# A change to a kernel

A Trainium2 kernel in raw Bass. Each change is traced through the code before it is run; then its result is given, and at the end why.

## The inputs

From the reference program:

~~~python
D_MODEL = 1024
BATCH = 1
SEQ = 1024
DEPTH = 1
CHUNK = 64
RET_HEADS = 8
RET_DQK = 64
RET_DV = 128
SB_HEADS = 8
SB_DH = 64
SB_BLOCK = 128
D_FF = 4 * D_MODEL
ROPE_BASE = 10000.0
EPS = 1e-6
RET_QK = RET_HEADS * RET_DQK
RET_V = RET_HEADS * RET_DV
SB_W = SB_HEADS * SB_DH
IN_SPLITS = (RET_QK, RET_QK, RET_V, RET_V, SB_W, SB_W, SB_W, D_MODEL, D_MODEL)
D_IN = 2 * RET_QK + 2 * RET_V + 3 * SB_W + 2 * D_MODEL
kernel_name = "hybrid_retention_stickbreaking_block"
_drawn_inputs = setup_inputs
def setup_inputs(seed: int = 0) -> dict:
    key = jax.random.key(seed)
    ks = jax.random.split(key, 18)
    nrm = jax.random.normal
    f32 = jnp.float32
    x = nrm(ks[0], (BATCH, SEQ, D_MODEL), f32)
    c = nrm(ks[1], (BATCH, D_MODEL), f32)
    offset = jax.random.randint(ks[2], (BATCH, 1), 0, 256, dtype=jnp.int32) * CHUNK
    positions = (offset + jnp.arange(SEQ, dtype=jnp.int32)[None, :]).astype(jnp.int32)
    ada_w = nrm(ks[3], (DEPTH, D_MODEL, 6 * D_MODEL), f32) * D_MODEL ** -0.5
    ada_b = 0.01 * nrm(ks[4], (DEPTH, 6 * D_MODEL), f32)
    pre_mix_g = 1.0 + 0.02 * nrm(ks[5], (DEPTH, D_MODEL), f32)
    post_mix_g = 1.0 + 0.02 * nrm(ks[6], (DEPTH, D_MODEL), f32)
    pre_ffn_g = 1.0 + 0.02 * nrm(ks[7], (DEPTH, D_MODEL), f32)
    post_ffn_g = 1.0 + 0.02 * nrm(ks[8], (DEPTH, D_MODEL), f32)
    w_in = nrm(ks[9], (DEPTH, D_MODEL, D_IN), f32) * D_MODEL ** -0.5
    ret_gn_g = 1.0 + 0.02 * nrm(ks[10], (DEPTH, RET_V), f32)
    w_ret_branch = nrm(ks[11], (DEPTH, RET_V, D_MODEL), f32) * RET_V ** -0.5
    w_sb_branch = nrm(ks[12], (DEPTH, SB_W, D_MODEL), f32) * SB_W ** -0.5
    w_out = nrm(ks[13], (DEPTH, D_MODEL, D_MODEL), f32) * D_MODEL ** -0.5
    w_ff1 = nrm(ks[14], (DEPTH, D_MODEL, D_FF), f32) * D_MODEL ** -0.5
    w_ff2 = nrm(ks[15], (DEPTH, D_FF, D_MODEL), f32) * D_FF ** -0.5
    return {"x": x, "c": c, "positions": positions, "ada_w": ada_w, "ada_b": ada_b,
            "pre_mix_g": pre_mix_g, "post_mix_g": post_mix_g, "pre_ffn_g": pre_ffn_g,
            "post_ffn_g": post_ffn_g, "w_in": w_in, "ret_gn_g": ret_gn_g,
            "w_ret_branch": w_ret_branch, "w_sb_branch": w_sb_branch, "w_out": w_out,
            "w_ff1": w_ff1, "w_ff2": w_ff2}
def setup_inputs(seed=0):
    import zlib
    import numpy as np
    out = dict(_drawn_inputs(seed))
    spreads = {}
    factors = {'ada_b': 3.199,
     'pre_mix_g': 3.441,
     'post_mix_g': 4.805,
     'pre_ffn_g': 53.121,
     'post_ffn_g': 81.11,
     'ret_gn_g': 60.729}
    for name, (base, spread) in spreads.items():
        noise = np.random.default_rng([zlib.crc32(name.encode()), seed]).standard_normal(out[name].shape)
        drawn = base * np.exp(spread * noise) if base else spread * noise
        out[name] = __import__('jax').numpy.asarray(drawn.astype(out[name].dtype))
    for name, factor in factors.items():
        out[name] = (out[name] * factor).astype(out[name].dtype)
    return out
~~~

## The kernel

This version passes the check below. Parts that the changes do not touch are left out, as marked.

~~~python
import math
from contextlib import ExitStack
import numpy as np
import concourse.bass as bass
from concourse import mybir
P = 128
D = 1024
S = 1024
T = S // P
KC = D // P
HALF = 512
CHUNK = 64
RET_HEADS, RET_DK, RET_DV = 8, 64, 128
SB_HEADS, SB_DH = 8, 64
D_FF = 4 * D
EPS = 1e-6
IN_SPLITS = (512, 512, 1024, 1024, 512, 512, 512, D, D)
PIECE = 2048
RAW = PIECE // 2
STICK_G, STICK_TILES = 2, 16
GATE_G, GATE_TILES = 2, 16
RET_G, RET_TILES = 4, 20
# ... lines 23 to 30 left out
PC_FF = PC_OUT + OUT_G
PIECES = PC_FF + 4 * FF_G
TL_STICK = 1
TL_GATE = TL_STICK + STICK_G * STICK_TILES
TL_RET = TL_GATE + GATE_G * GATE_TILES
# ... lines 36 to 38 left out
EA_STICK = 16
EA_GATE = EA_STICK + 16 * STICK_G
EA_RET = EA_GATE + 8 * GATE_G
EA_MERGE = EA_RET + 8 * RET_G
EA_OUT = EA_MERGE + 4 * MERGE_G
EA_FF = EA_OUT + OUT_TILES * OUT_G
EV_GATE = 0
EV_RET = EV_GATE + 8 * GATE_G
EV_MERGE = EV_RET + 12 * RET_G
EV_FF = EV_MERGE + 4 * MERGE_G
ADA_V = 8
RAW_STICK = 0
RAW_STICK_IT = 6 + 2 * ADA_V
RAW_GATE = RAW_STICK + STICK_G * RAW_STICK_IT
RAW_RET = RAW_GATE + 6 * GATE_G
RAW_MERGE = RAW_RET + 6 * RET_G
RAW_OUT = RAW_MERGE + 4 * MERGE_G
RAW_FF = RAW_OUT + 2 * OUT_G
# ... lines 57 to 62 stand in the diff
    def __init__(self, eng, sem):
        self.eng, self.sem, self.n, self.add = eng, sem, 0, None
    def __call__(self, instruction):
        self.n += 1
        instruction.then_inc(self.sem, 1)
        self.eng.wait_ge(self.sem, self.n if self.add is None else self.add + self.n)
    def enter(self, it, per):
        self.add, self.first, self.per = it * per, self.n, per
# ... lines 71 to 77 stand in the diff
    ctx = ExitStack()
    with ctx:
        def sem(name):
            return ctx.enter_context(nc.semaphore(name))
        def sb(name, shape, dt, c=ctx):
            return c.enter_context(nc.sbuf_tensor(name, shape, dt))
        w_hi = sb("w_hi", [P, 2, PIECE], f32r)
        w_lo = sb("w_lo", [P, 2, PIECE], f32r)
        raw = sb("raw", [P, 2, RAW], f32)
        id_f = sb("id_f", [P, P], f32)
# ... lines 88 to 91 left out
        ones = sb("ones", [P, 1], f32)
# ... lines 93 to 95 left out
        with ExitStack() as c:
            a_hi = sb("a_hi", [P, KC, S], f32r, c)
            a_lo = sb("a_lo", [P, KC, S], f32r, c)
# ... lines 99 to 108 left out
        with ExitStack() as c:
# ... lines 110 to 116 left out
            msk_f = sb("msk_f", [P, P], f32, c)
            scale1 = sb("scale1", [P, KC], f32, c)
            shift1 = sb("shift1", [P, KC], f32, c)
        with ExitStack() as c:
# ... lines 121 to 135 stand in the diff
            with ExitStack() as c2:
                m1s = sb("m1s", [P, KC, S], f32, c2)
        with ExitStack() as c:
            r_hi = sb("r_hi", [P, KC, S], f32r, c)
            r_lo = sb("r_lo", [P, KC, S], f32r, c)
            with ExitStack() as c2:
                qk = sb("qk", [P, T, 256], f32, c2)
# ... lines 143 to 161 left out
        ps = ctx.enter_context(nc.psum_tensor("ps", [P, 8, HALF], f32))
        pg = ps[:, 0:4, :]
        px = ps[:, 4:8, :]
        o_banks = ps[:, 3:5, 0:RET_DV]
        s_banks = ps[:, 5:7, 0:P]
        kv_bank = ps[:, 7, 0:2 * RET_DV]
# ... lines 168 to 173 stand in the diff
        w_split = sem("w_split")
        gemm_done = sem("gemm_done")
        ev_act, ev_dve = sem("ev_act"), sem("ev_dve")
        ada_sum = sem("ada_sum")
        ada_acc = sem("ada_acc")
        ada_mm, ada_ev, mods_out = sem("ada_mm"), sem("ada_ev"), sem("mods_out")
        act_own, dve_own = sem("act_own"), sem("dve_own")
# ... lines 181 to 186 stand in the diff
        m1_out, m1_in, cols_in, cols_ready = sem("m1_out"), sem("m1_in"), sem("cols_in"), sem("cols_ready")
        dp_in, rot_done, qk_tr, qkT_ready = [sem("dp_in0"), sem("dp_in1")], sem("rot_done"), sem("qk_tr"), sem("qkT_ready")
        kdec_done, s_done, st_ready, kv_done = sem("kdec_done"), sem("s_done"), sem("st_ready"), sem("kv_done")
        state_done, o_done, o_copied = sem("state_done"), sem("o_done"), sem("o_copied")
        rvar_ready, rroot_done, rnorm_done = sem("rvar_ready"), sem("rroot_done"), sem("rnorm_done")
# ... lines 192 to 203 left out
        def _(sp):
            def load(src, slot, after):
                if after is not None:
                    sp.wait_ge(*after)
                sp.dma_start(raw[:, slot, :], src).then_inc(raw_full[slot], 16)
# ... lines 209 to 216 left out
            sp.dma_start(xs[:, 4:8, :], xv[:, 4:8, :]).then_inc(x_in1, 16)
            for n in range(ADA_V):
                sp.dma_start(ada_s[:, 2 * n:2 * n + 2, :],
                             ada[2 * n:2 * n + 2, :, :].rearrange("k p n -> p k n")).then_inc(ada_in[n], 16)
            load(wstream[2, :, :], 0, (w_split, 2))
            load(wstream[3, :, :], 1, (w_split, 4))
# ... lines 223 to 241 stand in the diff
                         (w_split, 4 * n + 2 * slot - 2))
            ov = out.rearrange("(t p) d -> p t d", p=P)
            for t in range(T):
                sp.wait_ge(fin_ready, t + 1)
                sp.dma_start(ov[:, t, :], y[:, t, :]).then_inc(out_done, 16)
            sp.wait_ge(out_done, 16 * T)
        @block.gpsimd
        def _(pool):
            def piece(n, use, slot, free):
                if free is not None:
                    pool.wait_ge(gemm_done, free)
                for h in range(2):
                    part = slice(h * RAW, (h + 1) * RAW)
                    pool.wait_ge(raw_full[h], 16 * use)
                    nc.gpsimd.tensor_tensor(w_hi[:, slot, part], raw[:, h, :], zero[:, 0:1].broadcast_to([P, RAW]), ALU.add).then_inc(w_split, 1)
                    pool.wait_ge(w_split, 4 * n + 2 * h + 1)
                    nc.gpsimd.tensor_tensor(w_lo[:, slot, part], raw[:, h, :], w_hi[:, slot, part].bitcast(f32),
# ... lines 259 to 269 stand in the diff
                    piece(PC_RET + 6 * g + j, RAW_RET // 2 + 6 * g + j + 1, slot,
                          TL_RET + 2 * RET_TILES * g + free)
            with pool.Fori(0, MERGE_G) as g:
                for j, slot, free in ((0, 0, -4), (1, 1, 0)):
# ... lines 274 to 282 left out
        def _(pe):
            def tile(outp, lhs, rhs, chunks, sem=gemm_done):
                for k in range(chunks):
# ... lines 286 to 288 left out
                    last = nc.tensor.matmul(outp, ll, rh, start=False, stop=(k == chunks - 1))
                last.then_inc(sem, 1)
            def piece_T(n, slot, xh, xl, free, banks=pg, chunks=KC, cols=256, order=TT, sem=gemm_done):
                pe.wait_ge(w_split, 4 * n + 4)
                for j, (m, th) in enumerate(order):
                    if free(j) is not None:
                        pe.wait_ge(*free(j))
                    tile(banks[:, j % 4, :],
                         lambda k: tuple(w[:, slot, k * cols + m * P:k * cols + (m + 1) * P] for w in (w_hi, w_lo)),
                         lambda k: (xh[:, k, th * HALF:(th + 1) * HALF], xl[:, k, th * HALF:(th + 1) * HALF]),
                         chunks, sem)
            def piece_N(n, slot, xh, xl, free, chunks=KC, cols=256, after=None, tiles=range(T)):
                pe.wait_ge(w_split, 4 * n + 4)
                for t in tiles:
                    if free(t) is not None:
                        pe.wait_ge(*free(t))
                    tile(pg[:, t % 4, 0:cols],
                         lambda k: (xh[:, k, t * P:(t + 1) * P], xl[:, k, t * P:(t + 1) * P]),
                         lambda k: tuple(w[:, slot, k * cols:(k + 1) * cols] for w in (w_hi, w_lo)),
                         chunks)
                    if after:
                        after(t)
            pe.sem_inc(gemm_done, 1)
            pe.wait_ge(smalls_in, 64)
            def x_transposed(u):
                th, c = divmod(u, KC)
                pe.wait_ge(n1_x, 4 * (th + 1))
                bank, left = norm_bank(u)
                if left:
                    pe.wait_ge(ev_act, left)
                for q in range(4):
                    last = nc.tensor.transpose(bank[:, q * P:(q + 1) * P],
                                               xs[:, 4 * th + q, c * P:(c + 1) * P], id_f[:, :])
                last.then_inc(n1_tr, 1)
            for u in range(7):
                x_transposed(u)
# ... lines 325 to 391 stand in the diff
                piece_T(n, g % 2, a_hi, a_lo, lambda j: (ev_dve, ev - 3 + j) if g else None)
                piece_T(n + 1, 1 - g % 2, a_hi, a_lo, lambda j: (ev_act, ea + j + 1))
                piece_T(n + 2, g % 2, sbt_hi, sbt_lo, lambda j: (ev_act, ea + j + 5) if j < 4 else (ev_dve, ev + j - 3),
                        chunks=4, cols=HALF, order=tuple((m, th) for m in range(4) for th in range(2)))
            def ret_group(g, sub, it):
                ea, ev = EA_RET + 8 * g, EV_RET + 12 * g
                n = PC_RET + 3 * g
                def qk_transposed(i):
# ... lines 400 to 402 left out
                    for m in range(2):
                        last = nc.tensor.transpose(px[:, i % 2, m * P:(m + 1) * P], qk[:, i, m * P:(m + 1) * P], id_f[:, :])
# ... lines 405 to 408 left out
                def scores(i):
                    pe.wait_ge(qkT_ready, 8 * g + (8 if i == 0 else i + 1))
                    for h in range(2):
                        last = nc.tensor.matmul(s_banks[:, h, :], qkT[64 * h:64 * h + 64, i, P:2 * P],
                                                qkT[64 * h:64 * h + 64, i, 0:P], start=True, stop=True)
                    last.then_inc(s_done, 1)
# ... lines 415 to 517 left out
        def _(act):
# ... lines 519 to 533 left out
            for u in range(16):
                c = u % KC
                act.wait_ge(n1_tr, u + 1)
                if u >= 2:
                    act.wait_ge(n1_split, 2 * (u - 1))
                nc.scalar.activation(hf[:, u % 2, :], norm_bank(u)[0], ACT.Identity, bias=shift1[:, c:c + 1],
# ... lines 540 to 574 stand in the diff
            for g in range(GATE_G):
                for j in range(8):
                    m, th = TT[j % 4]
                    act.wait_ge(gemm_done, TL_GATE + GATE_TILES * g + j + 1)
                    nc.scalar.activation(m1s[:, 4 * g + 2 * (j // 4) + m, th * HALF:(th + 1) * HALF],
                                         pg[:, j % 4, :], ACT.Sigmoid).then_inc(ev_act, 1)
            act.wait_ge(ev_dve, 8 * GATE_G)
            act.dma_start(m1_dram[:, :, :], m1s[:, :, :]).then_inc(m1_out, 16)
            def ret_group(g, sub):
                act.dma_start(dp[:, sub, :, :], dprime[ds(g, 1), :, :, :].rearrange("a p h n -> (a p) h n")).then_inc(dp_in[sub], 16)
                tl = TL_RET + RET_TILES * g
# ... lines 586 to 698 left out
        def _(dve):
            own = Steps(dve, dve_own)
            V = nc.vector
            dve.sem_inc(gl_mm, 2)
            dve.sem_inc(ff_lo, 2)
# ... lines 704 to 711 stand in the diff
            own(V.tensor_copy(pos_f[:, :], pos_i[:, :]))
# ... lines 713 to 726 stand in the diff
                own(V.reciprocal(tiny[:, 24 + a:28 + a], tiny[:, 16 + a:20 + a]))
                for i in range(a, a + 4):
                    V.tensor_scalar(xs[:, i, :], xs[:, i, :], tiny[:, 24 + i:25 + i], None, ALU.mult).then_inc(n1_x, 1)
            norm_x(0)
            for i in range(T):
                last = V.tensor_scalar(ang[:, i, :], sm[:, C_FREQ:C_FREQ + 32], pos_f[:, i:i + 1], None, ALU.mult)
# ... lines 733 to 737 left out
            for bits in (6, 15, 24, 40):
                part = math.floor(rest * 2.0 ** bits) / 2.0 ** bits if bits < 40 else float(np.float32(rest))
                rest -= part
                own(V.scalar_tensor_tensor(ang[:, :, :], angk[:, :, :], -part, ang[:, :, :], ALU.mult, ALU.add))
            pi = float(np.nextafter(np.float32(math.pi), np.float32(0)))
            V.tensor_scalar(ang[:, :, :], ang[:, :, :], pi, -pi, ALU.min, ALU.max).then_inc(ang_ready, 1)
            dve.wait_ge(ang_ready, 1)
            V.scalar_tensor_tensor(angk[:, :, :], ang[:, :, :], -1.0, ang[:, :, :], ALU.mult, ALU.max).then_inc(ang_ready, 1)
# ... lines 746 to 752 stand in the diff
                    V.tensor_scalar(sums, ada_s[:, n, :], silu_c[:, 0:1], None, ALU.mult).then_inc(ada_sum, 1)
                else:
                    dve.wait_ge(ada_sum, n)
                    V.scalar_tensor_tensor(sums, ada_s[:, n, :], silu_c[:, k:k + 1], sums, ALU.mult, ALU.add).then_inc(ada_sum, 1)
            dve.wait_ge(ada_mm, 2)
            own(V.tensor_tensor(scale1[:, :], px[:, 3, 0:KC], sm[:, C_ADAB + 8:C_ADAB + 16], ALU.add))
            V.scalar_tensor_tensor(scale1[:, :], scale1[:, :], 1.0, sm[:, C_PREMIX:C_PREMIX + KC], ALU.add, ALU.mult).then_inc(ada_ev, 1)
            V.tensor_tensor(shift1[:, :], px[:, 3, KC:2 * KC], sm[:, C_ADAB:C_ADAB + 8], ALU.add).then_inc(ada_ev, 1)
            for u in range(16):
                th, c = divmod(u, KC)
                cols = slice(th * HALF, (th + 1) * HALF)
                dve.wait_ge(ev_act, u + 1)
# ... lines 765 to 811 stand in the diff
            V.tensor_tensor(shift2[:, :], shift2[:, :], sm[:, C_ADAB + 24:C_ADAB + 32], ALU.add).then_inc(cols_ready, 1)
            for g in range(GATE_G):
                for j in range(8):
                    m, th = divmod(j, 2)
                    dst = m1s[:, 4 * g + m, th * HALF:(th + 1) * HALF]
# ... lines 817 to 819 left out
            def ret_group(g, sub, it):
                tl, ev = TL_RET + RET_TILES * g, EV_RET + 12 * g
                def psum4(i):
                    return pg[:, i % 4, 0:256].rearrange("p (a h d) -> p a h d", a=4, h=2)
                for i in range(T):
                    dve.wait_ge(gemm_done, tl + i + 1)
                    dst = qk[:, i, :].rearrange("p (a h d) -> p a h d", a=4, h=2)
# ... lines 827 to 894 left out
                def low(u):
                    th, h = divmod(u, 2)
                    cols = slice(th * HALF, (th + 1) * HALF)
                    dve.wait_ge(r_hi_done, 4 * g + u + 1)
                    hi, lo = (t[:, ds(2 * g + h, 1), cols].rearrange("p a n -> p (a n)") for t in (r_hi, r_lo))
                    V.tensor_tensor(lo, wide[:, u % 2, :], hi.bitcast(f32), ALU.subtract).then_inc(r_lo_done, 1)
# ... lines 901 to 988 left out
            def ff_group(g):
# ... lines 990 to 994 left out
                for j in range(16):
                    d, t = divmod(j, 8)
                    dst = y[:, t, d * HALF:(d + 1) * HALF]
# ... lines 998 to 1006 left out
def weight_pieces(w_in, w_ret, w_sb, w_out, w_ff1, w_ff2):
    at = dict(zip(("qr", "kr", "vr", "gr", "qs", "ks", "vs", "ar", "as"), np.cumsum((0,) + IN_SPLITS[:-1])))
    def tall(w, *cols):
        block = np.concatenate([w[:, a:a + n] for a, n in cols], axis=1)
        return block.reshape(KC, P, 256).transpose(1, 0, 2).reshape(P, PIECE)
    def flat(w, row, col):
# ... lines 1013 to 1019 stand in the diff
        ps += [tall(w_in, (at["qr"] + 128 * g, 128), (at["kr"] + 128 * g, 128)),
               tall(w_in, (at["vr"] + 256 * g, 256)), tall(w_in, (at["gr"] + 256 * g, 256))]
    for g in range(MERGE_G):
        ps += [tall(w_in, (at["ar"] + 256 * g, 256)), tall(w_ret, (256 * g, 256))]
# ... lines 1024 to 1043 left out
def kernel(x, c, positions, ada_w, ada_b, pre_mix_g, post_mix_g, pre_ffn_g, post_ffn_g,
# ... lines 1045 to 1047 left out
    A = lambda a: np.asarray(a)
    cols = lambda v: np.asarray(v).reshape(-1, P).T
# ... lines 1050 to 1052 left out
    smalls = np.concatenate([cols(A(c)[0]), cols(A(pre_mix_g)[0]), cols(A(pre_ffn_g)[0])] + [cols(ab[v]) for v in range(6)]
                            + [cols(A(ret_gn_g)[0]), kdec, row2, row, chunk, freq], axis=1)
    aw = A(ada_w)[0].reshape(KC, P, 6, D).transpose(2, 0, 1, 3)
    n = np.arange(P)
# ... lines 1057 to 1063 stand in the diff
        "maskd": np.where(n[None, :] < n[:, None], 0.0, -1e30).astype(np.float32),
        "dprime": dp,
        "adab": ab,
        "postg": np.stack([A(post_mix_g)[0], A(post_ffn_g)[0]]),
# ... lines 1068 to 1077 left out
~~~

## The check

Each version is built for the chip and then run in the instruction-level simulator with its race detector on. The run must end, and the outputs must be finite and agree with the reference within bounds. A version can fail by a data race, a semaphore race, a deadlock, NaN or inf, wrong values, a read of memory that it has not written, or a refusal by the build. The simulator fills memory that was never written with NaN and refuses most reads of bytes that still belong to an earlier tile.

## Change 1, to the kernel above

~~~diff
--- before.py
+++ after.py
@@ -57,6 +57,10 @@
 C_C, C_PREMIX, C_PREFFN, C_ADAB, C_GN = 0, 8, 16, 24, 72
 C_KDEC, C_ROW2, C_ROW, C_CHUNK, C_FREQ, C_END = 80, 88, 96, 104, 108, 140
 MIX = [(c, slice(0, S)) for c in range(6)] + [(c, slice(th * HALF, (th + 1) * HALF)) for th in range(2) for c in (6, 7)]
+STICK_TILE = ([("q", 0, 0), ("k", 0, 1)] + [("v", t, (2 + t) % 4) for t in range(4)] +
+              [("q", 1, 1), ("k", 1, 3)] + [("v", t, 1 + 2 * (t % 2)) for t in range(4, 8)] +
+              [("q", 0, 0), ("k", 0, 1), ("q", 1, 1), ("k", 1, 3)])
+STICK_BESIDE = ({1: 6, 3: 7, 4: 8, 5: 9, 6: 10, 7: 11}, {3: 14, 7: 15})
 ADA_ORDER = (1, 0, 2, 4, 3, 5)
 TT = ((0, 0), (1, 0), (0, 1), (1, 1))
 class Steps:
@@ -71,7 +75,7 @@
     def leave(self, turns):
         assert self.n - self.first == self.per, (self.n - self.first, self.per)
         self.n, self.add = self.first + turns * self.per, None
-def build_block(nc, x, wstream, ada, smalls, pos, ident, maskd, dprime, adab, postg, out, m1_dram, mods, x2_dram):
+def build_block(nc, x, wstream, ada, ada_rows, smalls, pos, ident, maskd, dprime, adab, postg, out, m1_dram, mods, x2_dram):
     f32, f32r, bf16, i32 = mybir.dt.float32, mybir.dt.float32r, mybir.dt.bfloat16, mybir.dt.int32
     ALU, ACT = mybir.AluOpType, mybir.ActivationFunctionType
     ds = bass.ds
@@ -121,15 +125,14 @@
             sbt_hi = sb("sbt_hi", [P, 4, S], f32r, c)
             sbt_lo = sb("sbt_lo", [P, 4, S], f32r, c)
             with ExitStack() as c2:
-                qT = sb("qT", [P, 2, S], f32, c2)
-                kT = sb("kT", [P, 2, S], f32, c2)
+                qk_hi = sb("qk_hi", [P, 2, S], f32r, c2)
+                qk_lo = sb("qk_lo", [P, 2, S], f32r, c2)
                 vs = sb("vs", [P, T, 256], f32, c2)
+                aT = sb("aT", [P, 2, S], f32, c2)
                 sg = sb("sg", [P, 2, S], f32, c2)
-                pr = sb("pr", [P, 2, S + 8], f32, c2)
-                uu = sb("uu", [P, S], f32, c2)
-                aT = sb("aT", [P, 2, S], f32, c2)
-                on = sb("on", [P, 256], f32, c2)
-                acc = sb("acc", [P, D], f32, c2)
+                uu = sb("uu", [P, 2, S + 8], f32, c2)
+                on = sb("on", [P, P], f32, c2)
+                acc = sb("acc", [P, HALF], f32, c2)
                 silu_c = sb("silu_c", [P, KC], f32, c2)
                 id_b = sb("id_b", [P, P], bf16, c2)
                 msk_b = sb("msk_b", [P, P], bf16, c2)
@@ -168,6 +171,9 @@
         def norm_bank(u):
             bank = u if u < 7 else 0 if u == 7 else 2 + (u - 8) % 5
             return ps[:, bank, :], 0 if u < 7 else 1 if u == 7 else u - 5 if u < 13 else u - 4
+        def at_bank(u):
+            first = u % 2 if u < 8 else 0
+            return px[:, first:2, :].rearrange("p a n -> p (a n)")
         smalls_in, x_in0, x_in1, c_ready = sem("smalls_in"), sem("x_in0"), sem("x_in1"), sem("c_ready")
         raw_full = [sem("raw_full0"), sem("raw_full1")]
         zero_set = sem("zero_set")
@@ -181,6 +187,7 @@
         ang_ready, trig_done = sem("ang_ready"), sem("trig_done")
         n1_root, n1_x, n1_tr, n1_split = sem("n1_root"), sem("n1_x"), sem("n1_tr"), sem("n1_split")
         ada_in = [sem(f"ada_in{n}") for n in range(ADA_V)]
+        qk_low, ada_half = sem("qk_low"), sem("ada_half")
         z_done, sg_done, scan_done, a_done = sem("z_done"), sem("sg_done"), sem("scan_done"), sem("a_done")
         at_tr, at_ready, av_done = sem("at_tr"), sem("at_ready"), sem("av_done")
         on_ready, on_tr, sbt_ready = sem("on_ready"), sem("on_tr"), sem("sbt_ready")
@@ -223,19 +230,32 @@
             with sp.Fori(0, STICK_G) as g:
                 def weight(j, after):
                     load(wstream[ds(6 * g + j, 1), :, :].rearrange("a p n -> (a p) n"), j % 2, after)
-                for j in (4, 5):
-                    weight(j, (w_split, 12 * g + 2 * j - 2))
-                for v in range(2):
-                    for k in range(ADA_V):
-                        n = ADA_V * v + k
-                        src = ada[ds(2 * ADA_V * (g + 1) + n, 1), :, :].rearrange("a p n -> (a p) n")
-                        after = (w_split, 12 * g + 10 + 2 * n) if n < 2 else (ada_acc, 2 * ADA_V * g + n - 1)
-                        load(src, n % 2, after)
-                    if v == 1:
-                        for j in range(6, 10):
-                            weight(j, (ada_acc, 2 * ADA_V * g + 2 * ADA_V - 7 + j) if j < 8 else (w_split, 12 * g + 2 * j - 2))
-                    sp.wait_ge(ada_ev, 4 * g + 2 * v + 2 + 2)
-                    sp.dma_start(mods[ds(2 * g + v, 1), :], acc[0:1, :]).then_inc(mods_out, 16)
+                def ada_half_in(m, after):
+                    load(ada_rows[ds(16 * g + m, 1), :, :].rearrange("a p n -> (a p) n"), m % 2, after)
+                def row_out(sub, hv):
+                    sp.wait_ge(ada_ev, 2 + 4 * g + 2 * sub + hv + 1)
+                    sp.dma_start(mods[ds(2 * g + sub, 1), hv * HALF:(hv + 1) * HALF], acc[0:1, :]).then_inc(mods_out, 16)
+                weight(4, (w_split, 12 * g + 6))
+                weight(5, (w_split, 12 * g + 8))
+                for m in range(16):
+                    sub, n = divmod(m, 8)
+                    if m == 12:
+                        for j in (6, 7):
+                            weight(j, (ada_acc, 16 * g + 5 + j))
+                    if m < 2:
+                        after = (w_split, 12 * g + 10 + 2 * m)
+                    elif m in (12, 13):
+                        after = (w_split, 12 * g + 14 + 2 * (m - 12))
+                    else:
+                        after = (ada_acc, 16 * g + m - 1)
+                    ada_half_in(m, after)
+                    if n == 5:
+                        row_out(sub, 0)
+                    if m == 9:
+                        row_out(0, 1)
+                for j in (8, 9):
+                    weight(j, (ada_acc, 16 * g + 7 + j))
+                row_out(1, 1)
             with sp.Fori(PC_GATE + 2, PIECES) as n:
                 for slot in range(2):
                     load(wstream[ds(2 * n + slot, 1), :, :].rearrange("a p n -> (a p) n"), slot,
@@ -259,11 +279,12 @@
                                             ALU.subtract).then_inc(w_split, 1)
             nc.gpsimd.memset(zero[:, :], 0.0).then_inc(zero_set, 1)
             pool.wait_ge(zero_set, 1)
+            piece(0, 1, 0, TL_STICK)
+            piece(1, 2, 1, TL_STICK)
             with pool.Fori(0, STICK_G) as g:
-                for j, slot, free in ((0, 0, 0), (1, 1, 0), (2, 0, 4)):
-                    piece(3 * g + j, RAW_STICK // 2 + (RAW_STICK_IT // 2) * g + j + 1, slot,
-                          TL_STICK + STICK_TILES * g + free)
-            for j, free in enumerate((0, 0, 4, 8, 16, 20)):
+                for j, use, slot, free in ((2, 3, 0, 8), (3, 10, 0, 16), (4, 13, 1, 12)):
+                    piece(3 * g + j, (RAW_STICK_IT // 2) * g + use, slot, TL_STICK + STICK_TILES * g + free)
+            for j, free in ((2, 4), (3, 8), (4, 16), (5, 20)):
                 piece(PC_GATE + j, RAW_GATE // 2 + j + 1, j % 2, TL_GATE + free)
             with pool.Fori(0, RET_G // 2) as g:
                 for j, slot, free in ((0, 0, 0), (1, 1, 0), (2, 0, 8), (3, 1, 16), (4, 0, 20), (5, 1, 28)):
@@ -325,67 +346,119 @@
             for v in range(2):
                 pe.wait_ge(ada_sum, ADA_V * (v + 1))
                 for c in range(KC):
-                    last = nc.tensor.matmul(px[:, 3, v * KC + c:v * KC + c + 1], (acc, uu)[v][:, c * P:(c + 1) * P],
+                    last = nc.tensor.matmul(px[:, 3, v * KC + c:v * KC + c + 1], sg[:, v, c * P:(c + 1) * P],
                                             ones[:, 0:1], start=True, stop=True)
                 last.then_inc(ada_mm, 1)
             for u in range(7, 16):
                 x_transposed(u)
+            def passes(outp, hi, lo, r_hi_, r_lo_, start, stop):
+                nc.tensor.matmul(outp, hi, r_hi_, start=start, stop=False)
+                nc.tensor.matmul(outp, hi, r_lo_, start=False, stop=False)
+                return nc.tensor.matmul(outp, lo, r_hi_, start=False, stop=stop)
+            def stick_pair(g, sub):
+                G, base = 2 * g + sub, 32 * g + 16 * sub
+                def scores(s):
+                    i, h = divmod(s, 2)
+                    if s == 8:
+                        pe.wait_ge(qk_low, 8 * g + 4 * sub + 4)
+                        if sub == 0:
+                            pe.wait_ge(ev_act, EA_STICK + 16 * g + 12)
+                    w, rows_ = (i + 1) * P, slice(64 * h, 64 * h + 64)
+                    if s >= 2:
+                        pe.wait_ge(sg_done, 2 * base + 2 * (s - 1))
+                    for o in range(0, w, HALF):
+                        n = min(HALF, w - o)
+                        bank = pg[:, 2 * h + o // HALF, :]
+                        passes(bank[:, 0:n], *(t[rows_, 0, i * P:(i + 1) * P] for t in (qk_hi, qk_lo)),
+                               *(t[rows_, 1, o:o + n] for t in (qk_hi, qk_lo)), True, o + n < w)
+                    nc.tensor.matmul(bank[:, n - P:n], id_b[:, :], msk_b[:, :], start=False, stop=True).then_inc(z_done, 1)
+                def weights_transposed(u):
+                    i, first = u // 2, (u % 2 if u < 8 else 0)
+                    pe.wait_ge(a_done, base + u + 1)
+                    if u >= 8:
+                        pe.wait_ge(at_ready, base + u)
+                    elif u >= 2:
+                        pe.wait_ge(at_ready, base + u - 1)
+                    for b in range(i + 1):
+                        last = nc.tensor.transpose(px[:, first + b // 4, (b % 4) * P:(b % 4 + 1) * P],
+                                                   sg[:, u % 2, b * P:(b + 1) * P], id_f[:, :])
+                    last.then_inc(at_tr, 1)
+                def times_v(u):
+                    i, h = divmod(u, 2)
+                    pe.wait_ge(at_ready, base + u + 1)
+                    if h == 0 and i:
+                        pe.wait_ge(on_ready, 8 * G + i)
+                    e = slice((2 * sub + h) * SB_DH, (2 * sub + h + 1) * SB_DH)
+                    for b in range(i + 1):
+                        last = nc.tensor.matmul(px[:, 2, h * SB_DH:(h + 1) * SB_DH], aT[:, u % 2, b * P:(b + 1) * P],
+                                                vs[:, b, e], start=(b == 0), stop=(b == i))
+                    if h == 1:
+                        last.then_inc(av_done, 1)
+                def ada_row(hv):
+                    pe.wait_ge(ada_acc, 8 * G + 4 * (hv + 1))
+                    nc.tensor.matmul(px[0:1, 3, :], ones[:, 0:1], acc[:, :], start=True, stop=True).then_inc(ada_mm, 1)
+                def beside(s, part):
+                    if sub == 1 or s < 4:
+                        per = 4 if sub == 0 else 2
+                        j, first = (6, 14)[sub] + per * s // KC, per * s % KC + per // 2 * part
+                        stick_tile(g, j, first, first + per // 2)
+                    else:
+                        stick_tile(g, 8 + s - 4, 4 * part, 4 * part + 4)
+                for s in range(16 + 5):
+                    if s < 16:
+                        scores(s)
+                    if s < 8:
+                        beside(s, 0)
+                    if 2 <= s < 18:
+                        weights_transposed(s - 2)
+                    if s < 8:
+                        beside(s, 1)
+                    if 3 <= s < 19:
+                        times_v(s - 3)
+                    if s == 5:
+                        ada_row(0)
+                    if s >= 6 and s % 2 == 0:
+                        i = s // 2 - 3
+                        pe.wait_ge(on_ready, 8 * G + i + 1)
+                        if i == 0:
+                            pe.wait_ge(ada_ev, 2 + 2 * G + 1)
+                        else:
+                            pe.wait_ge(sbt_ready, 16 * G + 2 * i)
+                        nc.tensor.transpose(px[:, 3, 0:P], on[:, :], id_f[:, :]).then_inc(on_tr, 1)
+                pe.wait_ge(sbt_ready, 16 * G + 16)
+                ada_row(1)
+            def stick_tile(g, j, k0=0, k1=KC):
+                kind, tok, bank = STICK_TILE[j]
+                piece = 1 if kind == "v" else 0 if j < 12 else 2
+                slot, ea, low = piece % 2, EA_STICK + 16 * g, 8 * g
+                if k0 == 0:
+                    if j in (0, 2, 12):
+                        pe.wait_ge(w_split, 4 * (3 * g + piece) + 4)
+                    if j in (0, 6):
+                        pe.wait_ge(n1_split, 16 if j == 0 else 32)
+                    left = {4: (qk_low, low + 1), 5: (qk_low, low + 2), 6: (ev_act, ea + 6), 7: (ev_act, ea + 4), 8: (qk_low, low + 3),
+                            9: (qk_low, low + 4), 10: (ev_act, ea + 9), 11: (ev_act, ea + 10), 14: (qk_low, low + 6)}.get(j)
+                    if left:
+                        pe.wait_ge(*left)
+                for k in range(k0, k1):
+                    if kind == "v":
+                        l, r_ = ((a[:, k, tok * P:(tok + 1) * P] for a in (a_hi, a_lo)), (w[:, slot, k * 256:(k + 1) * 256] for w in (w_hi, w_lo)))
+                    else:
+                        m = "qk".index(kind)
+                        l, r_ = ((w[:, slot, k * 256 + m * P:k * 256 + (m + 1) * P] for w in (w_hi, w_lo)),
+                                 (a[:, k, tok * HALF:(tok + 1) * HALF] for a in (a_hi, a_lo)))
+                    last = passes(pg[:, bank, 0:256 if kind == "v" else HALF], *l, *r_, k == 0, k == KC - 1)
+                if k1 == KC:
+                    last.then_inc(gemm_done, 1)
             with pe.Fori(0, STICK_G) as g:
-                ea = EA_STICK + 16 * g
-                piece_T(3 * g, 0, a_hi, a_lo, lambda j: (n1_split, 16 * (j // 2 + 1)))
-                piece_T(3 * g + 1, 1, a_hi, a_lo, lambda j: (ev_act, ea + j + 1))
-                piece_N(3 * g + 2, 0, a_hi, a_lo, lambda j: (ev_act, ea + j + 5))
-                pe.wait_ge(ev_act, ea + 16)
-                for s in range(32 + 5):
-                    if s < 32:
-                        i, h = divmod(s, 4)
-                        w, rows_ = (i + 1) * P, slice(64 * (h % 2), 64 * (h % 2) + 64)
-                        if s >= 2:
-                            pe.wait_ge(sg_done, 64 * g + 2 * (s - 1))
-                        for o in range(0, w, HALF):
-                            n = min(HALF, w - o)
-                            bank = pg[:, 2 * (s % 2) + o // HALF, :]
-                            nc.tensor.matmul(bank[:, 0:n], qT[rows_, h // 2, i * P:(i + 1) * P],
-                                             kT[rows_, h // 2, o:o + n], start=True, stop=(o + n < w))
-                        nc.tensor.matmul(bank[:, n - P:n], id_b[:, :], msk_b[:, :],
-                                         start=False, stop=True).then_inc(z_done, 1)
-                    if 2 <= s < 34:
-                        u = s - 2
-                        pe.wait_ge(a_done, 32 * g + u + 1)
-                        if u:
-                            pe.wait_ge(at_ready, 32 * g + u)
-                        for b in range(u // 4 + 1):
-                            last = nc.tensor.transpose(px[:, b // 4, (b % 4) * P:(b % 4 + 1) * P],
-                                                       sg[:, u % 2, b * P:(b + 1) * P], id_f[:, :])
-                        last.then_inc(at_tr, 1)
-                    if 3 <= s < 35:
-                        u = s - 3
-                        i, h = divmod(u, 4)
-                        pe.wait_ge(at_ready, 32 * g + u + 1)
-                        if h == 0 and i:
-                            pe.wait_ge(on_ready, 8 * g + i)
-                        for b in range(i + 1):
-                            last = nc.tensor.matmul(px[:, 2, h * SB_DH:(h + 1) * SB_DH], aT[:, u % 2, b * P:(b + 1) * P],
-                                                    vs[:, b, h * SB_DH:(h + 1) * SB_DH], start=(b == 0), stop=(b == i))
-                        if h == 3:
-                            last.then_inc(av_done, 1)
-                    if s >= 8 and s % 4 == 0:
-                        i = s // 4 - 2
-                        pe.wait_ge(on_ready, 8 * g + i + 1)
-                        if i in (1, 2, 5, 6):
-                            pe.wait_ge(ada_ev, 4 * g + 2 + {1: 1, 2: 2, 5: 3, 6: 4}[i])
-                        if i:
-                            pe.wait_ge(sbt_ready, 16 * g + 2 * i)
-                        for m in range(2):
-                            last = nc.tensor.transpose(px[:, 3, m * P:(m + 1) * P], on[:, m * P:(m + 1) * P], id_f[:, :])
-                        last.then_inc(on_tr, 1)
-                    if s in (10, 14, 26, 30):
-                        v, half = divmod((10, 14, 26, 30).index(s), 2)
-                        pe.wait_ge(ada_acc, 2 * ADA_V * g + ADA_V * (v + 1))
-                        pe.wait_ge(sbt_ready, 16 * g + 2 * ((s - 8) // 4 + 1))
-                        nc.tensor.matmul(px[0:1, 3, :], ones[:, 0:1], acc[:, half * HALF:(half + 1) * HALF],
-                                         start=True, stop=True).then_inc(ada_mm, 1)
-                pe.wait_ge(sbt_ready, 16 * g + 16)
+                for j in range(6):
+                    stick_tile(g, j)
+                pe.wait_ge(ev_act, EA_STICK + 16 * g + 6)
+                stick_pair(g, 0)
+                stick_tile(g, 12)
+                stick_tile(g, 13)
+                pe.wait_ge(qk_low, 8 * g + 6)
+                stick_pair(g, 1)
             for g in range(GATE_G):
                 ea, ev = EA_GATE + 8 * g, EV_GATE + 8 * g
                 n = PC_GATE + 3 * g
@@ -540,35 +613,38 @@
                                      scale=scale1[:, c:c + 1]).then_inc(ev_act, 1)
             act.wait_ge(n1_split, 32)
             with act.Fori(0, STICK_G) as g:
-                tl, ea = TL_STICK + STICK_TILES * g, EA_STICK + 16 * g
-                for j in range(16):
-                    act.wait_ge(gemm_done, tl + j + 1)
-                    m, th = TT[j % 4]
-                    if j < 4:
-                        nc.scalar.activation(qT[:, m, th * HALF:(th + 1) * HALF], pg[:, j % 4, :], ACT.Copy,
-                                             scale=SB_DH ** -0.5).then_inc(ev_act, 1)
-                    elif j < 8:
-                        nc.scalar.activation(kT[:, m, th * HALF:(th + 1) * HALF], pg[:, j % 4, :], ACT.Copy).then_inc(ev_act, 1)
+                def high(j):
+                    act.wait_ge(gemm_done, TL_STICK + STICK_TILES * g + j + 1)
+                    kind, tok, bank = STICK_TILE[j]
+                    if kind == "v":
+                        nc.scalar.activation(vs[:, tok, :], pg[:, bank, 0:256], ACT.Copy).then_inc(ev_act, 1)
                     else:
-                        nc.scalar.activation(vs[:, j - 8, :], pg[:, j % 4, 0:256], ACT.Copy).then_inc(ev_act, 1)
-                for s in range(34):
-                    if s < 32:
-                        w, b = (s // 4 + 1) * P, s % 2
-                        z = pg[:, 2 * b:2 * b + 2, :].rearrange("p a n -> p (a n)")[:, 0:w]
-                        act.wait_ge(z_done, 32 * g + s + 1)
+                        nc.scalar.activation(qk_hi[:, "qk".index(kind), tok * HALF:(tok + 1) * HALF], pg[:, bank, :], ACT.Copy,
+                                             scale=SB_DH ** -0.5 if kind == "q" else 1.0).then_inc(ev_act, 1)
+                def pair(base, beside):
+                    for s in range(18):
+                        if s < 16:
+                            w, b = (s // 2 + 1) * P, s % 2
+                            z = pg[:, 2 * b:2 * b + 2, :].rearrange("p a n -> p (a n)")[:, 0:w]
+                            act.wait_ge(z_done, base + s + 1)
+                            if s >= 2:
+                                act.wait_ge(at_tr, base + s - 1)
+                            nc.scalar.activation(sg[:, b, 0:w], z, ACT.Sigmoid).then_inc(sg_done, 1)
+                            nc.scalar.activation(uu[:, b, S - w:S], z, ACT.Sigmoid, scale=-1.0).then_inc(sg_done, 1)
                         if s >= 2:
-                            act.wait_ge(at_tr, 32 * g + s - 1)
-                        nc.scalar.activation(sg[:, b, 0:w], z, ACT.Sigmoid).then_inc(sg_done, 1)
-                        if s:
-                            act.wait_ge(scan_done, 32 * g + s)
-                        nc.scalar.activation(uu[:, 0:w], z, ACT.Sigmoid, scale=-1.0).then_inc(sg_done, 1)
-                    if s >= 2:
-                        u = s - 2
-                        w = (u // 4 + 1) * P
-                        act.wait_ge(at_tr, 32 * g + u + 1)
-                        nc.scalar.activation(aT[:, u % 2, 0:w], px[:, 0:2, :].rearrange("p a n -> p (a n)")[:, 0:w],
-                                             ACT.Copy).then_inc(at_ready, 1)
-            act.wait_ge(mods_out, 16 * 4)
+                            u = s - 2
+                            w = (u // 2 + 1) * P
+                            act.wait_ge(at_tr, base + u + 1)
+                            nc.scalar.activation(aT[:, u % 2, 0:w], at_bank(u)[:, 0:w], ACT.Copy).then_inc(at_ready, 1)
+                        if s in beside:
+                            high(beside[s])
+                for j in range(6):
+                    high(j)
+                pair(32 * g, STICK_BESIDE[0])
+                for j in (12, 13):
+                    high(j)
+                pair(32 * g + 16, STICK_BESIDE[1])
+            act.wait_ge(mods_out, 16 * 8)
             with nc.allow_non_contiguous_dma(reason="two short vectors, one value per partition"):
                 act.dma_start(scale2[:, :], mods[1, :].rearrange("(c p) -> p c", p=P)).then_inc(cols_in, 16)
                 act.dma_start(shift2[:, :], mods[2, :].rearrange("(c p) -> p c", p=P)).then_inc(cols_in, 16)
@@ -704,8 +780,8 @@
             V.memset(ones[:, :], 1.0)
             V.memset(tiny[:, 90:91], math.pi / 2)
             V.memset(tiny[:, 91:92], EPS)
-            V.memset(pr[:, 0, S:S + 8], 1.0)
-            own(V.memset(pr[:, 1, S:S + 8], 1.0))
+            V.memset(uu[:, 0, S:S + 8], 1.0)
+            own(V.memset(uu[:, 1, S:S + 8], 1.0))
             dve.wait_ge(smalls_in, 64)
             V.tensor_copy(id_b[:, :], id_f[:, :])
             own(V.tensor_copy(msk_b[:, :], msk_f[:, :]))
@@ -713,14 +789,6 @@
             dve.wait_ge(c_ready, 1)
             V.tensor_tensor(silu_c[:, :], silu_c[:, :], sm[:, C_C:C_C + KC], ALU.mult).then_inc(c_ready, 1)
             dve.wait_ge(c_ready, 2)
-            def ada_step(k, n, slot, use):
-                dve.wait_ge(raw_full[slot], 16 * use)
-                if k == 0:
-                    V.tensor_scalar(acc[:, :], raw[:, slot, :], silu_c[:, 0:1], None, ALU.mult).then_inc(ada_acc, 1)
-                else:
-                    dve.wait_ge(ada_acc, n)
-                    V.scalar_tensor_tensor(acc[:, :], raw[:, slot, :], silu_c[:, k:k + 1], acc[:, :],
-                                           ALU.mult, ALU.add).then_inc(ada_acc, 1)
             def norm_x(th):
                 dve.wait_ge(n1_root, th + 1)
                 a = 4 * th
@@ -746,7 +814,7 @@
             norm_x(1)
             for n in range(2 * ADA_V):
                 v, k = divmod(n, ADA_V)
-                sums = (acc, uu)[v][:, :]
+                sums = sg[:, v, :]
                 if k % 2 == 0:
                     dve.wait_ge(ada_in[n // 2], 16)
                 if k == 0:
@@ -765,47 +833,73 @@
                 V.tensor_copy(a_hi[:, c, cols], hf[:, u % 2, :]).then_inc(n1_split, 1)
                 dve.wait_ge(n1_split, 2 * u + 1)
                 V.tensor_tensor(a_lo[:, c, cols], hf[:, u % 2, :], a_hi[:, c, cols].bitcast(f32), ALU.subtract).then_inc(n1_split, 1)
+            def ada_step(g, sub, n):
+                m, slot = 8 * sub + n, n % 2
+                dve.wait_ge(raw_full[slot], 16 * ((RAW_STICK_IT // 2) * g + 4 + m // 2 + (1 if m >= 12 else 0)))
+                if n % 4:
+                    dve.wait_ge(ada_acc, 16 * g + m)
+                elif n:
+                    dve.wait_ge(mods_out, 64 * g + 32 * sub + 16)
+                for e in range(2):
+                    k = 2 * (n % 4) + e
+                    part = raw[:, slot, e * HALF:(e + 1) * HALF]
+                    if e:
+                        dve.wait_ge(ada_half, 16 * g + m + 1)
+                    if k == 0:
+                        last = V.tensor_scalar(acc[:, :], part, silu_c[:, 0:1], None, ALU.mult)
+                    else:
+                        last = V.scalar_tensor_tensor(acc[:, :], part, silu_c[:, k:k + 1], acc[:, :], ALU.mult, ALU.add)
+                    last.then_inc((ada_half, ada_acc)[e], 1)
+            def stick_pair(g, sub, low):
+                G, base = 2 * g + sub, 32 * g + 16 * sub
+                def ada_row(hv):
+                    dve.wait_ge(ada_mm, 2 + 2 * G + hv + 1)
+                    V.tensor_copy(acc[0:1, :], px[0:1, 3, :]).then_inc(ada_ev, 1)
+                for s in range(22):
+                    if s == 6:
+                        ada_row(0)
+                    if s >= 5 and s % 2 == 1 and s <= 19:
+                        i = (s - 5) // 2
+                        dve.wait_ge(av_done, 8 * G + i + 1)
+                        if i:
+                            dve.wait_ge(on_tr, 8 * G + i)
+                        V.tensor_copy(on[:, :], px[:, 2, 0:P]).then_inc(on_ready, 1)
+                    if s >= 7 and s % 2 == 1:
+                        i = (s - 7) // 2
+                        dve.wait_ge(on_tr, 8 * G + i + 1)
+                        hi, lo = (t[:, ds(G, 1), i * P:(i + 1) * P].rearrange("p a n -> p (a n)") for t in (sbt_hi, sbt_lo))
+                        V.tensor_copy(hi, px[:, 3, 0:P]).then_inc(sbt_ready, 1)
+                        dve.wait_ge(sbt_ready, 16 * G + 2 * i + 1)
+                        V.tensor_tensor(lo, px[:, 3, 0:P], hi.bitcast(f32), ALU.subtract).then_inc(sbt_ready, 1)
+                    if s < 4:
+                        ada_step(g, sub, s)
+                    if 9 <= s < 13:
+                        ada_step(g, sub, s - 5)
+                    if s < 16:
+                        w, b = (s // 2 + 1) * P, s % 2
+                        prod = uu[:, b, S - w:S][:, ::-1]
+                        dve.wait_ge(sg_done, 2 * base + 2 * s + 2)
+                        V.tensor_tensor_scan(prod, prod, prod, 1.0, ALU.mult, ALU.bypass).then_inc(scan_done, 1)
+                        dve.wait_ge(scan_done, base + s + 1)
+                        V.tensor_tensor(sg[:, b, 0:w], sg[:, b, 0:w], uu[:, b, S - w + 1:S + 1], ALU.mult).then_inc(a_done, 1)
+                    j = STICK_BESIDE[sub].get(s)
+                    if j and STICK_TILE[j][0] != "v":
+                        low(j)
+                ada_row(1)
+                dve.wait_ge(mods_out, 64 * g + 32 * sub + 32)
             with dve.Fori(0, STICK_G) as g:
-                for s in range(38):
-                    if s >= 7 and s % 4 == 3:
-                        i = s // 4 - 1
-                        if i < 8:
-                            dve.wait_ge(av_done, 8 * g + i + 1)
-                            if i:
-                                dve.wait_ge(on_tr, 8 * g + i)
-                            V.tensor_copy(on[:, :], px[:, 2, 0:256]).then_inc(on_ready, 1)
-                    if s >= 9 and s % 4 == 1:
-                        i = s // 4 - 2
-                        if i < 8:
-                            dve.wait_ge(on_tr, 8 * g + i + 1)
-                            dst = [t[:, ds(2 * g, 2), i * P:(i + 1) * P] for t in (sbt_hi, sbt_lo)]
-                            src = px[:, 3, 0:256].rearrange("p (a n) -> p a n", a=2)
-                            V.tensor_copy(dst[0], src).then_inc(sbt_ready, 1)
-                            dve.wait_ge(sbt_ready, 16 * g + 2 * i + 1)
-                            V.tensor_tensor(dst[1], src, dst[0].bitcast(f32), ALU.subtract).then_inc(sbt_ready, 1)
-                    if s in (11, 15, 27, 31):
-                        e = (11, 15, 27, 31).index(s)
-                        half = e % 2
-                        dve.wait_ge(ada_mm, 4 * g + 2 + e + 1)
-                        V.tensor_copy(acc[0:1, half * HALF:(half + 1) * HALF], px[0:1, 3, :]).then_inc(ada_ev, 1)
-                    if s < 32 and s % 16 < 8:
-                        v, k = divmod(s, 16)
-                        if k == 0:
-                            if v:
-                                dve.wait_ge(mods_out, 32 * g + 16)
-                        n = ADA_V * v + k
-                        if k == 0 and v == 0:
-                            dve.wait_ge(ada_mm, 4 * g + 2)
-                        ada_step(k, 2 * ADA_V * g + n, n % 2,
-                                 (RAW_STICK + 6) // 2 + (RAW_STICK_IT // 2) * g + n // 2 + 1)
-                    if s < 32:
-                        w, b = (s // 4 + 1) * P, s % 2
-                        dve.wait_ge(sg_done, 64 * g + 2 * s + 2)
-                        V.tensor_tensor_scan(pr[:, b, S - w:S][:, ::-1], uu[:, 0:w][:, ::-1], uu[:, 0:w][:, ::-1],
-                                             1.0, ALU.mult, ALU.bypass).then_inc(scan_done, 1)
-                        dve.wait_ge(scan_done, 32 * g + s + 1)
-                        V.tensor_tensor(sg[:, b, 0:w], sg[:, b, 0:w], pr[:, b, S - w + 1:S + 1], ALU.mult).then_inc(a_done, 1)
-                dve.wait_ge(mods_out, 32 * g + 32)
+                def low(j):
+                    dve.wait_ge(ev_act, EA_STICK + 16 * g + j + 1)
+                    kind, tok, bank = STICK_TILE[j]
+                    m, cols = "qk".index(kind), slice(tok * HALF, (tok + 1) * HALF)
+                    V.scalar_tensor_tensor(qk_lo[:, m, cols], pg[:, bank, :], 1.0 if m else SB_DH ** -0.5,
+                                           qk_hi[:, m, cols].bitcast(f32), ALU.mult, ALU.subtract).then_inc(qk_low, 1)
+                low(0)
+                low(1)
+                stick_pair(g, 0, low)
+                low(12)
+                low(13)
+                stick_pair(g, 1, low)
             dve.wait_ge(cols_in, 32)
             own(V.tensor_tensor(scale2[:, :], scale2[:, :], sm[:, C_ADAB + 32:C_ADAB + 40], ALU.add))
             own(V.scalar_tensor_tensor(scale2[:, :], scale2[:, :], 1.0, sm[:, C_PREFFN:C_PREFFN + KC], ALU.add, ALU.mult))
@@ -1013,7 +1107,9 @@
         return w[row:row + HALF, col:col + HALF].reshape(4, P, HALF).transpose(1, 0, 2).reshape(P, PIECE)
     ps = []
     for g in range(STICK_G):
-        ps += [tall(w_in, (at[n] + 256 * g, 256)) for n in ("qs", "ks", "vs")]
+        a, b = 256 * g, 256 * g + 128
+        ps += [tall(w_in, (at["qs"] + a, 128), (at["ks"] + a, 128)), tall(w_in, (at["vs"] + a, 256)),
+               tall(w_in, (at["qs"] + b, 128), (at["ks"] + b, 128))]
     for g in range(GATE_G):
         ps += [tall(w_in, (at["as"] + 512 * g + 256 * j, 256)) for j in range(2)] + [flat(w_sb, 0, 512 * g)]
     for g in range(RET_G):
@@ -1057,7 +1153,9 @@
     ins = {
         "x": A(x)[0],
         "wstream": weight_pieces(*(A(w)[0] for w in (w_in, w_ret_branch, w_sb_branch, w_out, w_ff1, w_ff2))),
-        "ada": np.concatenate([aw[v] for v in ADA_ORDER]),
+        "ada": np.concatenate([aw[v] for v in ADA_ORDER[:2]]),
+        "ada_rows": np.concatenate([aw[v][:, :, h * HALF:(h + 1) * HALF].reshape(4, 2, P, HALF).transpose(0, 2, 1, 3).reshape(4, P, RAW)
+                                    for v in ADA_ORDER[2:] for h in range(2)]),
         "smalls": smalls,
         "pos": A(positions)[0].reshape(T, P).T,
         "ident": np.eye(P, dtype=np.float32),
~~~

### Trace

1. The hunks, in diff order.
 - Constants: `STICK_TILE` and `STICK_BESIDE` give each of 16 projection tiles a kind, token index and bank, and place some tiles beside the scores.
 - Signature: `ada_rows` is added.
 - SBUF: `qT`, `kT`, `pr` go; `qk_hi`, `qk_lo` (f32r) come; `uu` becomes two padded rows; `on` and `acc` shrink.
 - `at_bank` picks px banks 0 and 1; semaphores `qk_low` and `ada_half` are new.
 - SP: a new order of weight pieces and ada halves through the two raw slots, with half rows written to `mods`.
 - Pool: pieces 0 and 1 move before the loop; the loop holds pieces 3g+2, 3g+3, 3g+4; two gate pieces leave the tail.
 - PE: ada sums are read from `sg`; scores take three f32r passes plus the mask; `stick_tile` runs beside `stick_pair`.
 - ACT: `high` and `pair`; the `mods_out` wait becomes 128.
 - DVE: pads, `ada_step`, `stick_pair`, `low`.
 - Host: piece columns are regrouped and `ada_rows` is built.

2. SBUF growth. `qT`+`kT` (16 KiB) become `qk_hi`+`qk_lo` (16 KiB). `pr` plus `uu` were 8256+4096 bytes; the new `uu` is 8256. `on` goes from 1024 to 512 and `acc` from 4096 to 2048. The total shrinks, so space closes.

3. Does raw slot 0 count correctly? Pieces 0 and 1 take uses 1 and 2. In trip g=0, `weight(4)` is use 3; m=0,2,...,10 are uses 4 to 9; `weight(6)` is 10; m=12 and 14 are 11 and 12; `weight(8)` is 13. Pool's `(2, 3, 0, 8), (3, 10, 0, 16), (4, 13, 1, 12)` agrees, and so does `4 + m // 2 + (1 if m >= 12 else 0)`. Each trip adds 11 per slot, which is RAW_STICK_IT // 2 = 22 // 2. After two trips slot 0 has 24 uses; gate piece j=2 asks for 22+2+1 = 25. The counts close.

4. Do the raw slots get freed correctly? m=0 waits `(w_split, 12 * g + 10 + 2 * m)`, which is 10. Piece 2 raises w_split to 9 and 10 with its first half, the half held in raw slot 0. m=12 waits 14, piece 3's first half. `weight(6)` waits ada_acc 11, meaning m=10 is consumed. `weight(8)` waits 15, meaning m=14 is consumed. These guards match their data.

5. Does piece 2 wait for the right tiles? It overwrites w slot 0, which tiles 0, 1, 6 and 7 read as piece 0. `free` is TL_STICK + 8 = 9. gemm_done starts with `pe.sem_inc(gemm_done, 1)` and each finished tile adds one, so 9 means that tiles 0 to 7 have finished. The guard is necessary for the data.

6. When does tile 7 finish? PE runs `stick_tile(g, j)` for j=0..5, so gemm_done is 7, then enters `stick_pair(g, 0)`. In `beside`, per=4:
 - s=0, tile 6: k 0..2, then 2..4.
 - s=1, tile 6: k 4..6, then 6..8. gemm_done becomes 8.
 - s=2, tile 7: k 0..2, then 2..4.
 - s=3, tile 7: k 4..6, then 6..8. gemm_done becomes 9.
 Between the two parts at s=2 PE calls `weights_transposed(0)`, whose first line is `pe.wait_ge(a_done, base + u + 1)`: a_done >= 1.

7. Who raises a_done to 1? Only DVE's `V.tensor_tensor(sg[:, b, 0:w], ...)...then_inc(a_done, 1)` at s=0 of its `stick_pair`. That line follows `if s < 4: ada_step(g, sub, s)` in the same turn, so DVE first runs `ada_step(0, 0, 0)`. Its first line waits `raw_full[0]` at 16 * (0 + 4 + 0 + 0) = 64.

8. Can raw_full[0] reach 64 before a_done reaches 1? Uses 1 to 3 give 48. The fourth is m=0, held by SP until w_split >= 10. Pool holds piece 2 at `pool.wait_ge(gemm_done, 9)`. PE is at gemm_done 8, with half of tile 7 unissued, at a_done >= 1. DVE's wait stands ahead of the scan in its own stream. The cycle is DVE → SP → Pool → PE → DVE. Could ACT break it? ACT increments none of raw_full, w_split, gemm_done or a_done. Could the scores fill the gap? They increment z_done only. No other printed increment closes the gap, so g=0 stops here on every schedule.

9. Is it certain that PE and DVE get that far? `low(0)` and `low(1)` need ev_act 17 and 18, given by `high(0)` and `high(1)` after tiles 0 and 1. Tile 4 needs qk_low 1 and tile 5 needs qk_low 2; both follow. scores(2) waits sg_done 2, which ACT supplies at s=0 with no DVE help. Tile 7 waits ev_act ea+4, which the sixth evacuation has passed. Nothing stops the run earlier, and the cycle is reached.

10. Tiles before that point: are their banks free at g=0? The normalisation's u=13 and u=14 use banks 2 and 3, and ACT reads them. Tile 2 writes bank 2 and tile 3 bank 3. Tile 0 waits `w_split` 4 and n1_split 16, which covers u=0..7; tile 2 adds `w_split` 8 and no `left`. The last transposes wait at most ev_act 11. The old `16 * (j // 2 + 1)` asked for 32 before bank 2. The printed waits therefore do not order ACT's reads of u=13 and u=14 before these writes.
 The Trainium skill's PSUM page says that two engines on one bank and quadrant at the same time raise a collision. The 48 N=512 matmuls of tiles 0 and 1 stand in between; at about 216 ns each they take roughly 10 µs, while about three short ACT/DVE turns remain. An actual overlap is unlikely, but a detector that goes by ordering alone could object. This fault stays possible.

11. The other half of the pair: do the sub=1 ada steps have the same cycle? m=8..11 need only earlier ada_acc values. m=12 needs piece 3, so tile 15, which PE finishes at s=7; DVE asks for it at s=9, after a_done for s=8. That side closes.

12. `uu` scan: ACT writes S-w..S of `uu`, the scan runs in place reversed, and the product reads S-w+1..S+1, whose last column is the pad set to 1.0. ACT rewrites row b at s after at_tr s-1, which follows a_done of s-2. This closes.

13. `mods`: four half rows per trip give 64, matching `64 * g`, and 128 after both, matching `16 * 8`. DVE's n=4 wait of 16 is met by `row_out(sub, 0)` at n=5, issued after loads that need at most ada_acc 4. This closes.

14. Weighing. Step 8 is a cycle on every schedule: DVE's first ada half needs the raw slot of piece 2, piece 2 needs tile 7, and tile 7 sits behind a transpose that needs DVE's product from the same turn. Step 10 lies earlier in the program but depends on timing or on how strictly ordering is judged, so it is the chief rival. The forecast is that the simulator stops in the first stick trip with the engines waiting on each other.

Verdict before the run: it deadlocks (chance of passing: 2 in 100).

### Result

The version failed with a data race.

~~~text
PsumBankConflict: PSUM bank conflict (core 0): PE WRITE(ps) and the earlier Activation READ(ps) both use PSUM bank 2, partitions 0-31, and nothing orders them: the earlier instruction is Activation instruction #27 and engine PE is only synchronized with Activation instructions through #24.
Prior Instruction I-6561 : ACT Activation wait:S[n1_split]>=24 out=[dt.float32@hf_set+512:[[1024, 128], [1, 512]]] in=[dt.float32@ps_set+1024:[[4096, 128], [1, 512]], dt.float32@shift1_set+5:[[8, 128], [1, 1]], dt.float32@scale1_set+5:[[8, 128], [1, 1]], 0] func=ActivationFunctionType.Identity  update:S[ev_act]++1
Current Instruction I-1053 :  PE Matmult wait:S[w_split]>=R[PE_tmp_1050] out=[dt.float32@ps_set+1024:[[4096, 128], [1, 256]]] in=[dt.float32r@w_hi_set+2048:[[4096, 128], [1, 256]], dt.float32r@a_hi_set:[[8192, 128], [1, 128]]] start_tensor_calc=True stop_tensor_calc=False tile_size=(128, 128) tile_position=(0, 0) 
~~~

## Trying a fix

Step 10 found it: Activation #27 is u=13 (`hf` row 1, column 5, n1_split 24), read from bank 2; the matmul is tile 2. Tiles 2 and 3 need ev_act 14 and 15. Step 8's cycle, still hidden, needs DVE's first ada half after a_done 2.

~~~diff
--- before.py
+++ after.py
@@ -437,5 +437,6 @@
                     if j in (0, 6):
                         pe.wait_ge(n1_split, 16 if j == 0 else 32)
-                    left = {4: (qk_low, low + 1), 5: (qk_low, low + 2), 6: (ev_act, ea + 6), 7: (ev_act, ea + 4), 8: (qk_low, low + 3),
+                    left = {2: (ev_act, 14), 3: (ev_act, 15),
+                            4: (qk_low, low + 1), 5: (qk_low, low + 2), 6: (ev_act, ea + 6), 7: (ev_act, ea + 4), 8: (qk_low, low + 3),
                             9: (qk_low, low + 4), 10: (ev_act, ea + 9), 11: (ev_act, ea + 10), 14: (qk_low, low + 6)}.get(j)
                     if left:
@@ -872,6 +873,6 @@
                         dve.wait_ge(sbt_ready, 16 * G + 2 * i + 1)
                         V.tensor_tensor(lo, px[:, 3, 0:P], hi.bitcast(f32), ALU.subtract).then_inc(sbt_ready, 1)
-                    if s < 4:
-                        ada_step(g, sub, s)
+                    if 2 <= s < 6:
+                        ada_step(g, sub, s - 2)
                     if 9 <= s < 13:
                         ada_step(g, sub, s - 5)
~~~

The two waits order ACT's reads of u=13 and u=14 before tiles 2 and 3. With the ada halves at turns 2 to 5, a_done reaches 2 first, so PE can finish tile 7 and release piece 2. The fourth half still precedes `ada_row(0)` at turn 6, and no count or space total changes. The risk is a further fault behind these, in left-out lines or in the aliasing of `sg` and `uu`. Chance of passing: 82 in 100.

The patched version passed the check.

The run bears out both edits together, with no count or space fault behind them; neither was tested alone, and the patched version was not run on a chip. Both orderings are supplied, so it cures. "needs DVE's first ada half after a_done 2" is too narrow: loading m=0 and m=1 before piece 2 in SP's order, with the waits and use counts adjusted, is another place to mend. Moving m=0 alone would not do, because DVE would then wait for m=1 ahead of the scan that leads to a_done 2. Given up: tiles 2 and 3 may wait for ACT, and the first four ada halves of each pair come two turns later, also at sub=1.

## Why change 1 failed

The deciding rule is in both the message and the Trainium skill's PSUM page: two engines on one bank and quadrant need ordering. Before the change, `n1_split` 32 stood ahead of the first tile in bank 2, and it follows `ev_act` 16. It moved to tile 6 because v tiles 2 to 5 need no second-half tokens; the bank was forgotten.

The page adds that hardware does not arbitrate. On a chip an overlap would raise an error or give wrong data. Tiles 0 and 1 in between make it unlikely, but nothing excludes it.

The second fault's rule is that a wait holds everything behind it in its engine's stream. Before the change all projection tiles came ahead of the scores, so no stick piece depended on a tile behind an `a_done` wait of the same trip.

The trace in hindsight. Step 10 found the very pair, then set it aside: "An actual overlap is unlikely, but a detector that goes by ordering alone could object." Step 14 ranked it below the hang as dependent on timing. The assumption was that estimated durations bear on an ordering check. The missing order is certain on every schedule, and tile 2 issues before `stick_pair`, so it is met first. Step 9's "Nothing stops the run earlier" was false for the same reason.

The cycle in steps 5 to 8 recounts correctly. Step 8's "with half of tile 7 unissued" was false: step 6's own list puts only k=0 and k=1 of eight before the `a_done` wait, which leaves three quarters unissued; the cycle is the same. It would have hung next by this recount, but no run had the bank order alone. In the patched version the first ada half follows a_done 2, so the cycle is gone.

To carry over. When projection tiles are reordered, check each tile's wait against the last reader of its PSUM bank as well as against its operands, and rank an unordered bank pair by its place in the program rather than by estimated time.
